# A change to a kernel

A Trainium2 kernel in raw Bass. Each change is traced through the code before it is run; then its result is given, and at the end why.

## The inputs

From the reference program:

~~~python
D_MODEL = 1024
BATCH = 1
SEQ = 256
DEPTH = 1
D_MIX = D_MODEL
HEAD_DIM = 64
D_ATTN = D_MIX // 2
N_Q_HEADS = D_ATTN // HEAD_DIM
N_KV_HEADS = 2
Q_PER_KV = N_Q_HEADS // N_KV_HEADS
WINDOW = 128
BLOCK = WINDOW
D_SSM = D_MIX - D_ATTN
SSM_GROUP = 16
N_SSM_GROUPS = D_SSM // SSM_GROUP
STATE = 64
D_KV = N_KV_HEADS * HEAD_DIM
D_IN = D_ATTN + 2 * D_KV + D_SSM
D_FF = ((8 * D_MODEL // 3 + 127) // 128) * 128
N_MOD = 9
EPS = 1e-6
DEPTH_2 = 2
RMS_EPS = 1e-6
D_FF_2 = 2816
MACARON_WEIGHT = 0.5
N_EVEN = (DEPTH_2 + 1) // 2
N_ODD = DEPTH_2 // 2
POOL_WIDTH = D_MODEL // 2
POOL_GROUPS = 4
POOL_GROUP_DIM = POOL_WIDTH // POOL_GROUPS
POOL_WINDOWS = (2, 4, 8, 16)
HYENA_WIDTH = D_MODEL // 2
HYENA_ORDER = 2
HYENA_SHORT_CONV = 3
HYENA_POS_DIM = 33
HYENA_FILTER_HIDDEN = 64
HYENA_FAST_DECAY_PCT = 0.3
HYENA_SLOW_DECAY_PCT = 1.5
HYENA_DECAY_TARGET = 1e-2
EVEN_IN_WIDTH = POOL_WIDTH + (HYENA_ORDER + 1) * HYENA_WIDTH
EVEN_OUT_WIDTH = POOL_WIDTH + HYENA_WIDTH
def setup_inputs(seed=0):
    out = dict(first_inputs(seed))
    for name, value in second_inputs(seed + 1).items():
        if name != "x":
            out[name + "_2"] = value
    return out
def setup_inputs(seed=0):
    import zlib
    import numpy as np
    out = dict(_drawn_inputs(seed))
    spreads = {}
    factors = {'g_pre_ff1': 3.622,
     'g_post_ff1': 4.798,
     'ssm_a_re': 8.0,
     'ssm_log_step': 2.886,
     'ssm_b_re': 3.159,
     'ssm_b_im': 3.277,
     'ssm_c_re': 3.066,
     'ssm_c_im': 3.217,
     'ssm_b_glu': 8.0,
     'g_attn_out': 2.694,
     'g_ssm_out': 3.086,
     'g_pre_ff2': 3.872,
     'g_post_ff2': 5.959,
     'pool_scale_2': 3.084,
     'mla_q_norm_g_2': 8.0,
     'mla_kv_norm_g_2': 8.0}
    for name, (base, spread) in spreads.items():
        noise = np.random.default_rng([zlib.crc32(name.encode()), seed]).standard_normal(out[name].shape)
        drawn = base * np.exp(spread * noise) if base else spread * noise
        out[name] = __import__('jax').numpy.asarray(drawn.astype(out[name].dtype))
    for name, factor in factors.items():
        out[name] = (out[name] * factor).astype(out[name].dtype)
    return out
~~~

## The kernel

This version passes the check below. Parts that the changes do not touch are left out, as marked.

~~~python
import math
from contextlib import ExitStack
import numpy as np
import concourse.bass as bass
from concourse import mybir
F32 = mybir.dt.float32
F32R = mybir.dt.float32r
I32 = mybir.dt.int32
ALU = mybir.AluOpType
ACT = mybir.ActivationFunctionType
AX = mybir.AxisListType
P = 128
D = 1024
KT = D // P
SEQ = 256
MT = SEQ // P
# ... lines 17 to 19 left out
RING = 6
# ... lines 21 to 26 left out
ADA_RING = 5
ADA_MIDDLE = (2, 3, 4, 6, 7)
ADA_FIRST = 2 * KT
# ... lines 30 to 43 left out
COLS = {}
# ... lines 45 to 59 left out
def build_program(nc, panels, ada, cols, rows, sinks, ssm_mats, skip, tables, pool_mats, rope, near,
                  pool_w, decay, mlp_w, feats, x_in, out, spectrum, last_stage):
    ctx = ExitStack()
    with ctx:
# ... lines 64 to 67 left out
        X = sb("X", [P, MT, D])
# ... lines 69 to 76 left out
        ident = sb("ident", [P, P])
        ones = sb("ones", [P, P])
        mods = sb("mods", [P, 6, KT])
# ... lines 80 to 84 left out
        def region(at, *shape):
            size = int(np.prod(shape))
            assert at + size <= ARENA, (at, shape)
            v = arena[:, at:at + size]
            if len(shape) == 2:
                return v.rearrange("p (a b) -> p a b", b=shape[1])
            if len(shape) == 3:
                return v.rearrange("p (a b c) -> p a b c", b=shape[1], c=shape[2])
            return v
        gated_sum = region(0, MT, D)
# ... lines 95 to 101 stand in the diff
        ada_ring = region(6144, ADA_RING, D)
        gate_row = region(11264, D)
# ... lines 104 to 115 left out
        def col(name, i=0, n=1):
            at, _ = COLS[name]
            return C[:, at + i:at + i + n]
        bank = [ctx.enter_context(nc.psum_tensor(f"bank{i}", [P, 512], F32)) for i in range(8)]
        raw_loaded = [sem(f"raw_loaded{i}") for i in range(RING)]
        ada_loaded = [sem(f"ada_loaded{i}") for i in range(ADA_RING)]
# ... lines 122 to 124 left out
        ada_used = sem("ada_used")
# ... lines 126 to 138 left out
        def split_hi(act, g0, i=0):
            slot = g0 % RING
            act.wait_ge(raw_loaded[slot], 16 * (g0 // RING + 1) + 16 * i)
            if g0 >= RING:
                act.wait_ge(panel_used, g0 - (RING - 1) + RING * i)
            act.activation(w_hi[:, slot, :], raw[:, slot, :], ACT.Copy).then_inc(hi_ready, 1)
        def split_lo(dve, g0, i=0):
            slot = g0 % RING
# ... lines 147 to 149 left out
        def act_panels(act, first, n):
            for g in range(first, min(first + n, TOTAL)):
                split_hi(act, g)
# ... lines 153 to 161 left out
        def channel_product(pe, out_ap, g0, i=0, k_tiles=KT, at=0, k0=0, used=True, norm=None):
            slot = g0 % RING
# ... lines 164 to 174 left out
        def token_quarter(pe, g0, q, xh, xl, start, stop):
            slot, m, w = g0 % RING, q // 2, quarter(q)
# ... lines 177 to 206 left out
        diag_done = sem("diag_done")
        turned = sem("turned")
# ... lines 209 to 213 left out
        diag = sb("diag", [P, MT, P])
# ... lines 215 to 225 left out
        def norm_scalars(n):
            if n in (0, 1, 2):
                return pre_scale[:, n, :], mods[:, 2 * n, :]
            at, _ = COLS["norm_g"]
            return C[:, at + (n - 3) * KT:at + (n - 2) * KT], None
        def mean_square(act, q, source, at):
            return act.activation(squares[:, q, :], source, ACT.Square, scale=D ** -0.5,
                                  accum_out=stat[:, at + q:at + q + 1])
        def quarter(q):
# ... lines 235 to 241 stand in the diff
                    act.wait_ge(x_done, 4 * (n - 1) + i + 1)
                mean_square(act, q, X[:, q // 2, quarter(q)], SS).then_inc(square_done, 1)
        def turned_out(n, k):
            b, half = (4 + k % 4, k // 4) if plain(n) else (4 + k // 2, k % 2)
            return bank[b][:, half * SEQ:(half + 1) * SEQ]
        def of_channel(n, k):
            return KT * n + (k if plain(n) else k | 1) + 1
        def norm_act_rest(act, n):
            sc, sh = norm_scalars(n)
            for k in range(KT):
                act.wait_ge(turned, of_channel(n, k))
                act.activation(h_hi[:, k, :], turned_out(n, k), ACT.Identity, scale=sc[:, k:k + 1],
                               bias=0.0 if sh is None else sh[:, k:k + 1]).then_inc(h_hi_done, 1)
# ... lines 255 to 268 left out
        def row_act(act, n):
            act.wait_ge(row_product, rows_before(n) + 1)
            act.activation(rstd_row[:, :], row_bank(n)[:, 0:SEQ], ACT.Copy).then_inc(row_done, 1)
        def row_bank(n):
            return bank[3 if STAGES[n][0] == "ffn" else 6]
        def row_pe(pe, n):
            pe.wait_ge(diag_done, 2 * n + 2)
# ... lines 276 to 283 left out
        def diag_dve(dve, n):
            for m in range(MT):
                dve.wait_ge(rstd_done, 2 * n + m + 1)
                dve.tensor_scalar(diag[:, m, :], ident[:, :], stat[:, RS + m:RS + m + 1], None,
                                  ALU.mult).then_inc(diag_done, 1)
        def half_dve(dve, order):
            order(dve.tensor_scalar(stat[:, HALF_RS:HALF_RS + 2], stat[:, RS:RS + 2], 0.5, None, ALU.mult))
        def low_dve(dve, n, order, lo=0, hi=KT):
            sc, sh = norm_scalars(n)
            for k in range(lo, hi):
                dve.wait_ge(h_hi_done, of_channel(n, k))
                ps = turned_out(n, k)
                hi_part = h_hi[:, k, :].bitcast(F32)
                if sh is None:
# ... lines 298 to 305 left out
            return 4 * (n - 1) + by_quarter(n - 1).index(2 * m + half) + 1
        def turn_pe(pe, n, k, m):
# ... lines 308 to 313 stand in the diff
                    pe.wait_ge(x_done, added(n, 0, m))
                    for k in range(4):
# ... lines 316 to 318 left out
                for k in range(4):
                    pe.wait_ge(h_lo_done, KT * n + k + 1)
                    first(k)
# ... lines 322 to 324 left out
                for k in range(4, KT):
                    pe.wait_ge(h_lo_done, KT * n + k + 1)
# ... lines 327 to 339 stand in the diff
        silu_done = sem("silu_done")
        hidden_done = sem("hidden_done")
# ... lines 342 to 355 left out
        def ffn_pe(pe, n):
# ... lines 357 to 378 left out
            def tiles(lo, hi):
                with pe.Fori(lo, hi) as i:
                    up(2, i)
# ... lines 382 to 389 stand in the diff
                near_map_pe(pe)
                tiles(4, 5)
# ... lines 392 to 411 left out
        def ffn_act(act, n):
            base, s0, at = FIRST[("ffn", n)], FT * n, STAGES.index(("ffn", n))
            def hidden(f, i=0):
                if plain(at):
                    act.wait_ge(gate_scaled, gates_before(n) + f + 1 + 2 * i)
                    act.activation(ffn_buf[:, f % 2, :], gate_buf[:, f % 2, :],
                                   ACT.Silu).then_inc(silu_done, 1)
                else:
                    act.wait_ge(panel_used, base + (3 * f + 1 if f else 2) + RING * i)
                    act.activation(ffn_buf[:, f % 2, :], gate_out(at, f), ACT.Silu).then_inc(silu_done, 1)
                act.wait_ge(hidden_done, s0 + f + 1 + 2 * i)
                act.activation(f_hi[:, f % 2, :], ffn_buf[:, 2 + f % 2, :],
                               ACT.Copy).then_inc(f_hi_done, 1)
# ... lines 425 to 454 left out
        def ffn_dve(dve, n, order):
# ... lines 456 to 476 left out
            def tiles(lo, hi, middle=False, late=False):
                with dve.Fori(lo, hi) as i:
                    for f in (2, 3):
# ... lines 480 to 485 left out
                        elif late and f == 3:
                            hidden(f, i, between=lambda: ada_add_late(dve, i))
# ... lines 488 to 493 stand in the diff
            if n == 0:
# ... lines 495 to 548 left out
        def boundary_dve(dve, kind, n, at, order):
# ... lines 550 to 560 left out
            if plain(at + 1):
# ... lines 562 to 564 left out
                diag_dve(dve, at + 1)
# ... lines 566 to 568 left out
        c_ready = sem("c_ready")
        x_loaded = sem("x_loaded")
        small_loaded = sem("small_loaded")
# ... lines 572 to 576 left out
        column_sums = sem("column_sums")
        mods_done = sem("mods_done")
        gate_sums = sem("gate_sums")
        c_act = stat[:, 16:16 + KT]
        def ada_multiply_add(dve, a, dst, src, c):
# ... lines 582 to 595 stand in the diff
            dve.wait_ge(gate_1_loaded, 16 * (ADA_RING if k < ADA_RING else KT))
            ada_multiply_add(dve, ADA_GATE_1 + k, acc_gate_1, ada_ring[:, slot, :], c_act[:, k:k + 1])
        def ada_add_middle(dve, c, i):
            a = ADA_FIRST + c
            slot = a % ADA_RING
            dve.wait_ge(ada_loaded[slot], 16 * (a // ADA_RING + 1) + 16 * i)
            c_k = c_act.rearrange("p (k o) -> p k o", o=1)[:, i, :]
            ada_multiply_add(dve, a + ADA_RING * i, acc[:, c, :], ada_ring[:, slot, :], c_k)
        def ada_add_late(dve, i):
            dve.wait_ge(late_loaded, 16 + 16 * i)
            c = c_act.rearrange("p (k o) -> p k o", o=1)
            ada_multiply_add(dve, ADA_GATE_2 + i, acc_gate_2, late_panel, c[:, i, :])
        def sum_columns(pe, part, to, at):
            mm = None
            for k in range(KT):
# ... lines 611 to 625 stand in the diff
        def gate_pe(pe, r, part, banks, second_wait=None):
            pe.wait_ge(ada_used, (ADA_GATE_1, ADA_GATE_2, ADA_GATE_2 + KT)[r])
# ... lines 628 to 639 left out
        def ada_middle_pe(pe):
            pe.wait_ge(ada_used, ADA_GATE_1)
            pe.wait_ge(map_evacuated, INPUT_MAP)
            for j in range(4):
# ... lines 644 to 650 stand in the diff
            order(dve.scalar_tensor_tensor(out=pre_scale[:, 1, :], in0=mods[:, 3, :], scalar=1.0,
                                           in1=col("g_pre", 8, 8), op0=ALU.add, op1=ALU.mult))
            dve.scalar_tensor_tensor(out=pre_scale[:, 2, :], in0=mods[:, 5, :], scalar=1.0,
                                     in1=col("g_pre", 16, 8), op0=ALU.add,
                                     op1=ALU.mult).then_inc(mods_done, 1)
            gate_dve(dve, 0, (7, 6), order)
        def start_gate(pool, order, dst, r):
            order(pool.memset(dst, 0.0))
            pool.dma_start(dst[0:1, :], rows[r:r + 1, :]).then_inc(acc_ready, 16)
        def load_gain(pool, r):
            pool.dma_start(gate_row, rows[3 + r:4 + r, :].partition_broadcast(P)).then_inc(
                gain_loaded, 16)
        def ada_middle_pool(pool, order):
            pool.wait_ge(h_lo_done, KT)
            order(pool.memset(acc[:, 1:, :], 0.0))
            start_gate(pool, order, acc[:, 0, :], 0)
        def load_gate_1(pool, lo, hi):
            for k in range(lo, hi):
                a = ADA_GATE_1 + k
                pool.wait_ge(ada_used, a - (ADA_RING - 1))
                pool.dma_start(ada_ring[:, a % ADA_RING, :], ada[a]).then_inc(gate_1_loaded, 16)
# ... lines 672 to 676 left out
        def gate_2_pool(pool, order):
# ... lines 678 to 680 left out
            with pool.Fori(0, KT) as i:
                pool.wait_ge(ada_used, ADA_GATE_2 + i)
# ... lines 683 to 695 left out
        def round_off(dve, order, arg, k, turns, hi, lo):
            order(dve.tensor_scalar(k, arg, turns, MAGIC, ALU.mult, ALU.add))
# ... lines 698 to 711 stand in the diff
            order(dve.tensor_tensor(pr(XR), pr(DT), col("a_re", 0, 16), ALU.mult))
            order(dve.tensor_tensor(pr(YI), pr(DT), col("a_im", 0, 16), ALU.mult))
            round_off(dve, order, pr(YI), pr(T1), 1.0 / TWO_PI, TWO_PI_HI, TWO_PI_LO)
            dve.tensor_scalar(pr(YI), pr(YI), PI_BELOW, -PI_BELOW, ALU.min,
                              ALU.max).then_inc(angles_ready, 1)
        def params_rest_dve(dve, order):
            dve.wait_ge(angles_done, 3)
            order(dve.tensor_scalar(pr(REC), pr(TANH), -1.0, 1.0, ALU.mult, ALU.add))
            order(dve.reciprocal(pr(REC), pr(REC)))
            order(dve.scalar_tensor_tensor(out=pr(RAD), in0=pr(TANH), scalar=1.0, in1=pr(REC),
                                           op0=ALU.add, op1=ALU.mult))
            order(dve.scalar_tensor_tensor(out=pr(EM1), in0=pr(TANH), scalar=2.0, in1=pr(REC),
                                           op0=ALU.mult, op1=ALU.mult))
            order(dve.scalar_tensor_tensor(out=pr(COSM1), in0=pr(SINH), scalar=-2.0, in1=pr(SINH),
                                           op0=ALU.mult, op1=ALU.mult))
            order(dve.tensor_scalar(pr(COS), pr(COSM1), 1.0, None, ALU.add))
            order(dve.tensor_tensor(pr(LR), pr(EM1), pr(COS), ALU.mult))
            order(dve.tensor_tensor(pr(LR), pr(LR), pr(COSM1), ALU.add))
            order(dve.tensor_tensor(pr(LI), pr(RAD), pr(SIN), ALU.mult))
            are, aim = col("a_re", 0, 16), col("a_im", 0, 16)
            order(dve.tensor_tensor(pr(T0), are, are, ALU.mult))
            order(dve.tensor_tensor(pr(T1), aim, aim, ALU.mult))
            order(dve.tensor_tensor(pr(INV), pr(T0), pr(T1), ALU.add))
            order(dve.reciprocal(pr(INV), pr(INV)))
            order(dve.tensor_tensor(pr(T0), pr(LR), are, ALU.mult))
            order(dve.tensor_tensor(pr(T1), pr(LI), aim, ALU.mult))
            order(dve.tensor_tensor(pr(T0), pr(T0), pr(T1), ALU.add))
            order(dve.tensor_tensor(pr(CR), pr(T0), pr(INV), ALU.mult))
            order(dve.tensor_tensor(pr(T0), pr(LI), are, ALU.mult))
            order(dve.tensor_tensor(pr(T1), pr(LR), aim, ALU.mult))
            order(dve.tensor_tensor(pr(T0), pr(T0), pr(T1), ALU.subtract))
            dve.tensor_tensor(pr(CI), pr(T0), pr(INV), ALU.mult).then_inc(params_done, 1)
        def params_act(act):
            act.wait_ge(angles_ready, 1)
            act.activation(pr(SIN), pr(YI), ACT.Sin).then_inc(angles_done, 1)
            act.activation(pr(SINH), pr(YI), ACT.Sin, scale=0.5).then_inc(angles_done, 1)
        def params_rest_act(act):
            act.activation(pr(TANH), pr(XR), ACT.Tanh, scale=0.5).then_inc(angles_done, 1)
# ... lines 750 to 763 left out
        def tables_pool(pool, order):
            pool.wait_ge(params_done, 1)
            pool.wait_ge(spectrum_stored, 32)
# ... lines 767 to 815 left out
        def widen_act(act, to, source, j):
            for part in range(2):
                for g in range(2):
                    out = to[:, part, :, :].rearrange("p s (j g c) -> p s j g c", g=2, c=16)[:, :, :, g, :]
                    name = "minus_mask_n" if part and j else "mask_n"
                    act.activation(out, source[part].rearrange("p s (j c) -> p s j c", c=16), ACT.Copy,
                                   scale=col(name, g)).then_inc(map_evacuated, 1)
# ... lines 823 to 851 left out
        def input_map_act(act, part):
            for r in range(4):
                n = 4 * part + r
                act.wait_ge(map_in_psum, n + 2)
                act.activation(input_map[:, part, 4 * r:4 * r + 4, :].rearrange("p s n -> p (s n)"),
                               bank[6 + n % 2][:, :], ACT.Copy).then_inc(map_evacuated, 1)
# ... lines 858 to 860 left out
        spec_loaded = sem("spec_loaded")
        decay_loaded = sem("decay_loaded")
# ... lines 863 to 866 left out
        decay_done = sem("decay_done")
        taps_done = sem("taps_done")
        tap_squares = sem("tap_squares")
        tap_sums = sem("tap_sums")
        filter_sums = sem("filter_sums")
# ... lines 872 to 875 left out
        spec_done = sem("spec_done")
        spectrum_stored = sem("spectrum_stored")
        dft = region(11264, 2, 2, SEQ)
        filter_out = region(14336, 2048)
        taps = region(16384, 4, 512)
        decays = region(18432, MT, 1024)
# ... lines 882 to 900 stand in the diff
                if layer:
# ... lines 902 to 933 stand in the diff
                                        col("sin_freq", layer)[0:64, :], ALU.add, ALU.mult))
# ... lines 935 to 948 stand in the diff
                    dve.wait_ge(taps_product, 4 * o + q + 1)
                    dve.wait_ge(decay_done, 2 * o + m + 1)
                    if o:
# ... lines 952 to 1011 stand in the diff
                if o:
# ... lines 1013 to 1016 left out
            def add_squares(o):
                pool.wait_ge(tap_squares, 4 * o + 4)
                order(pool.tensor_tensor(tap_sq[0], tap_sq[0], tap_sq[1], ALU.add))
                order(pool.tensor_tensor(tap_sq[2], tap_sq[2], tap_sq[3], ALU.add))
                pool.tensor_tensor(tap_sq[0], tap_sq[0], tap_sq[2], ALU.add).then_inc(squares_added, 1)
            def store(o):
                pool.wait_ge(spec_done, 4 * o + 4)
                pool.dma_start(spectrum[o], spec[:, :, :]).then_inc(spectrum_stored, 16)
            even(0)
            add_squares(0)
            even(1)
# ... lines 1028 to 1033 stand in the diff
                pool.tensor_tensor(f, f, stat[:, MINUS_HALF:MINUS_HALF + 4], ALU.pow).then_inc(filter_scaled, 1)
        u_t = region(4096, 4, SEQ)
# ... lines 1036 to 1232 left out
        def mix1_act(act, order):
# ... lines 1234 to 1246 left out
            act.activation(v_tok[:, :, :].rearrange("p m c -> p (m c)"), bank[4][:, 0:SEQ],
                           ACT.Copy).then_inc(v_ready, 1)
# ... lines 1249 to 1256 left out
            for b in range(2):
                act.activation(h_hi[:, 4 + 2 * b:6 + 2 * b, :], y32[:, 2 * b:2 * b + 2, :],
                               ACT.Copy).then_inc(y_hi, 1)
# ... lines 1260 to 1269 left out
            for head in range(8):
# ... lines 1271 to 1273 left out
                act.activation(p_turned[:, head % 2, :], bank[4 + head % 2][:, 0:384],
                               ACT.Copy).then_inc(p_evac, 1)
# ... lines 1276 to 1279 left out
            for n in range(4):
                act.wait_ge(panel_used, M1 + 11 + n // 2)
                act.activation(gate_in[:, n, :], bank[6 + n // 2][:, (n % 2) * SEQ:(n % 2 + 1) * SEQ],
                               ACT.Sigmoid, bias=col("b_glu", n)).then_inc(sig_done, 1)
            for k in range(4):
                act.wait_ge(attn_turned, k // 2 + 1)
                act.activation(h32[:, k, :], bank[4 + k // 2][:, (k % 2) * SEQ:(k % 2 + 1) * SEQ],
                               ACT.Copy, scale=col("g_attn", k)).then_inc(m_evac, 1)
            for b in range(2):
                act.wait_ge(m_evac, 2 * b + 2)
                act.activation(h_hi[:, 2 * b:2 * b + 2, :], h32[:, 2 * b:2 * b + 2, :],
                               ACT.Copy).then_inc(m_hi, 1)
# ... lines 1292 to 1296 left out
            for b in range(2, 4):
                act.wait_ge(m_evac, 2 * b + 2)
                act.activation(h_hi[:, 2 * b:2 * b + 2, :], h32[:, 2 * b:2 * b + 2, :],
                               ACT.Copy).then_inc(m_hi, 1)
# ... lines 1301 to 1304 left out
        def mix1_pool(pool, order):
            gate_1_pool(pool, order)
            pool.dma_start(sink_row, sinks.partition_broadcast(P)).then_inc(near_loaded, 16)
# ... lines 1308 to 1359 left out
        def mix1_dve(dve, order):
# ... lines 1361 to 1365 left out
            dve.wait_ge(ada_used, ADA_GATE_2)
# ... lines 1367 to 1572 left out
        def mix2_act(act, order):
# ... lines 1574 to 1586 left out
            def bias(o):
                for c in range(4):
                    act.wait_ge(*((z_done, c + 1) if o else (conv_done, c + 1)))
                    act.activation(z_bias[:, c, :], conv[:, c, :], ACT.Copy,
                                   scale=col("bias", 4 * o + c)).then_inc(z_biased, 1)
# ... lines 1592 to 1598 left out
            for j in range(12):
                split_hi(act, M2 + 7 + j)
                centre(j)
                if j == 4:
                    for b in range(2):
                        act.wait_ge(averages_done, b + 1)
                        act.activation(averaged[:, 2 * b:2 * b + 2, :].rearrange("p g t -> p (g t)"),
                                       bank[6 + b][:, :], ACT.Copy).then_inc(averages_evac, 1)
# ... lines 1607 to 1610 left out
                if j == 9:
                    for g in range(4):
                        act.wait_ge(grouped_done, g // 2 + 1)
                        act.activation(h32[:, g, :], bank[6 + g // 2][:, (g % 2) * SEQ:(g % 2 + 1) * SEQ],
                                       ACT.Copy, scale=col("pool_scale", g)).then_inc(m2_evac, 1)
# ... lines 1616 to 1626 left out
        def mix2_dve(dve, order):
# ... lines 1628 to 1631 left out
            def taps_of(j):
                dve.wait_ge(conv_centre, j + 1)
                tile = (j + 8) % 12
                src, dst = part[:, j % 2, :], conv[:, j, :]
# ... lines 1636 to 1841 left out
        def mix3_act(act, order):
# ... lines 1843 to 1848 left out
            for n in range(3):
                act.activation(latent_g[:, n, :], bank[n // 2][:, SEQ * (n % 2):SEQ * (n % 2) + SEQ],
                               ACT.Copy, scale=col("q_g", n) if n < 2 else col("kv_g")).then_inc(
# ... lines 1852 to 1854 left out
            act.activation(h_hi[:, 0:3, :], latent[:, :, :], ACT.Copy).then_inc(latent_hi, 1)
            act_panels(act, M3 + 6, 4)
            for b in range(4):
                act.wait_ge(panel_used, M3 + 5 + b // 2)
                order(act.activation(by_head(q_rows, b, 0), of_bank(b, 0), ACT.Copy))
                act.activation(by_head(q_rows, b, 1), of_bank(b, 1), ACT.Copy).then_inc(q_evac, 1)
# ... lines 1861 to 1870 left out
            for half in range(2):
                act.activation(values[:, 0, 512 * half:512 * half + 512], bank[half][:, :],
                               ACT.Copy).then_inc(kv_act, 1)
# ... lines 1874 to 1885 left out
            for b in range(4):
                act.wait_ge(attended_turned, b + 1)
                act.activation(h_hi[:, 2 * b:2 * b + 2, :].rearrange("p k t -> p (k t)"),
                               bank[4 + b][:, :], ACT.Copy).then_inc(m3_hi, 1)
# ... lines 1890 to 1980 left out
        final_row = region(13824, D)
        final = region(0, MT, D)
        @block.sync
        def _(sp):
            def load_panel(g0, i=0):
                slot = g0 % RING
                if g0 >= RING:
                    sp.wait_ge(lo_ready, g0 - (RING - 1) + RING * i)
                sp.dma_start(raw[:, slot, :], panels[g0 + RING * i]).then_inc(raw_loaded[slot], 16)
            def load_ada(a, i=0):
                slot = a % ADA_RING
                if a >= ADA_RING:
# ... lines 1993 to 1998 stand in the diff
            for g in range(8):
                load_panel(g)
            with sp.Fori(0, KT) as i:
                for half, chunks in enumerate(((0, 1), (2, 3, 4))):
                    for j in range(3):
                        load_panel(8 + 3 * half + j, i)
                    for c in chunks:
                        load_ada(ADA_FIRST + c, i)
            done, total = 8 + KT * RING, min(last_panel(*stages[-1]) + 3, TOTAL)
            turns = (total - done) // RING
            if turns:
                with sp.Fori(0, turns) as i:
# ... lines 2011 to 2015 left out
        def _(pool):
            order = Order(pool, pool_order)
            pool.memset(ones[:, :], 1.0).then_inc(const_ready, 1)
            pool.memset(stat[:, MINUS_HALF:MINUS_HALF + 4], -0.5).then_inc(const_ready, 1)
# ... lines 2020 to 2026 stand in the diff
                if kind == "mix1":
# ... lines 2028 to 2039 left out
                if at == 7:
                    pool.dma_start(final_row, rows[6:7, :].partition_broadcast(P)).then_inc(final_loaded, 16)
# ... lines 2042 to 2044 left out
            pool.wait_ge(out_stored, 32)
# ... lines 2046 to 2064 stand in the diff
                elif kind == "mix1":
                    mix1_act(act, order)
# ... lines 2067 to 2071 left out
                    add_act(act, kind, n, at)
                norm_act(act, at + 1)
# ... lines 2074 to 2092 stand in the diff
                    ffn_dve(dve, n, order)
                elif kind == "mix1":
# ... lines 2095 to 2102 left out
            for m in range(MT):
                dve.wait_ge(rstd_done, 2 * last + m + 1)
                dve.scalar_tensor_tensor(out=final[:, m, :], in0=X[:, m, :],
                                         scalar=stat[:, RS + m:RS + m + 1], in1=final_row[:, :],
                                         op0=ALU.mult, op1=ALU.mult).then_inc(final_done, 1)
# ... lines 2108 to 2116 stand in the diff
                elif kind == "mix1":
                    mix1_pe(pe)
# ... lines 2119 to 2123 left out
def stream_of_panels(a):
# ... lines 2125 to 2129 left out
    def ffn(gate, up, down):
        g, u, d = columns(gate), columns(up), down.reshape(FT, P, D)
        order = [g[0], u[0]]
# ... lines 2133 to 2188 left out
    for (name, v), (key, (_, n)) in zip(parts, COLS.items()):
        assert name == key and v.shape == (P, n), (name, v.shape, n)
    return np.concatenate([v for _, v in parts], 1)
def shape_constants():
# ... lines 2193 to 2197 left out
    for w in (2, 4, 8, 16):
        lo = np.clip(t - w // 2, 0, SEQ)
        hi = np.clip(t - w // 2 + w, 0, SEQ)
# ... lines 2201 to 2220 left out
def lay_out(a):
# ... lines 2222 to 2225 left out
    b_ada = a["b_ada"].reshape(9, D)
# ... lines 2227 to 2232 left out
    mlp_w = np.zeros((64, 2240), np.float32)
# ... lines 2234 to 2258 left out
~~~

## The check

Each version is built for the chip and then run in the instruction-level simulator with its race detector on. The run must end, and the outputs must be finite and agree with the reference within bounds. A version can fail by a data race, a semaphore race, a deadlock, NaN or inf, wrong values, a read of memory that it has not written, or a refusal by the build. The simulator fills memory that was never written with NaN and refuses most reads of bytes that still belong to an earlier tile. The race detector takes semaphore waits and drains, with what follows from them, as order. Queue order serves between TensorE's matmuls and transposes, except in the row-tile case below; on another engine it does not order a compute instruction's write after an earlier compute instruction's read, whatever the distance. It also counts as data races, when nothing orders them, two engines on one PSUM bank and 32-partition quadrant, reads included; two matmuls from different row tiles of one tiling mode into one bank and quadrant; and two Pool instructions in which different Q7 cores both read or both write the same 16 partitions, the cores being counted from each operand's start partition. A wait on an engine's compute instruction covers its earlier compute instructions. Most reads of SBUF or PSUM bytes last written under another tensor's name are refused, padding included.

## Change 1, to the kernel above

~~~diff
--- before.py
+++ after.py
@@ -95,7 +95,6 @@
         h32 = region(2048, KT, SEQ)
         squares = region(2048, 4, 512)
         acc = region(0, len(ADA_MIDDLE), D)
-        acc0 = region(4096, 2, D)
         acc_gate_1 = region(0, D)
         acc_gate_2 = region(4096, D)
         late_panel = region(5120, D)
@@ -235,7 +234,7 @@
             return slice((q % 2) * 512, (q % 2) * 512 + 512)
         def norm_act_squares(act, n, lo=0, hi=4):
             if n == 0:
-                act.wait_ge(x_loaded, 16)
+                act.wait_ge(x_loaded, 32)
             for i in range(lo, hi):
                 q = by_quarter(n - 1)[i]
                 if n:
@@ -308,6 +307,14 @@
             tr = pe.transpose(turned_out(n, k)[:, m * P:(m + 1) * P], X[:, m, k * P:(k + 1) * P], ident[:, :])
             if m == MT - 1:
                 tr.then_inc(turned, 1)
+        def norm_turn_pe(pe, n):
+            for m in range(MT):
+                pe.wait_ge(diag_done, 2 * n + m + 1)
+                for k in range(KT):
+                    mm = pe.matmul(turned_out(n, k)[:, m * P:(m + 1) * P], X[:, m, k * P:(k + 1) * P],
+                                   diag[:, m, :], start=True, stop=True)
+                    if m == MT - 1:
+                        mm.then_inc(turned, 1)
         def norm_pe(pe, n, first):
             if plain(n):
                 for m in range(MT):
@@ -327,13 +334,8 @@
                     first(k)
                 row_pe(pe, n)
                 return
-            for m in range(MT):
-                pe.wait_ge(diag_done, 2 * n + m + 1)
-                for k in range(KT):
-                    mm = pe.matmul(turned_out(n, k)[:, m * P:(m + 1) * P], X[:, m, k * P:(k + 1) * P],
-                                   diag[:, m, :], start=True, stop=True)
-                    if m == MT - 1:
-                        mm.then_inc(turned, 1)
+            if n:
+                norm_turn_pe(pe, n)
             for k in range(KT):
                 pe.wait_ge(h_lo_done, KT * n + k + 1)
                 first(k)
@@ -382,8 +384,14 @@
                     down(1, i)
                     up(3, i)
                     down(2, i)
+            if n == 0:
+                pe.wait_ge(spec_done, 8)
             norm_pe(pe, at, first_up)
+            if n == 0:
+                filter_sums_pe(pe, 1)
             up(1)
+            if n == 0:
+                pe.wait_ge(filter_sums, 1)
             down(0, start=True)
             if n == 0:
                 tiles(0, 4)
@@ -488,6 +496,9 @@
                         else:
                             hidden(f, i)
             dve_panels(dve, base + 3, 2)
+            if n == 0:
+                params_rest_dve(dve, order)
+                filter_sums_dve(dve)
             hidden(0)
             dve_panels(dve, base + 5, 3)
             hidden(1)
@@ -582,14 +593,6 @@
             dve.wait_ge(ada_used, a)
             dve.scalar_tensor_tensor(out=dst, in0=src, scalar=c, in1=dst, op0=ALU.mult,
                                      op1=ALU.add).then_inc(ada_used, 1)
-        def ada_add(dve, a, dst):
-            slot, k = a % ADA_RING, a % KT
-            dve.wait_ge(ada_loaded[slot], 16 * (a // ADA_RING + 1))
-            if k == 0:
-                dve.tensor_scalar(dst, ada_ring[:, slot, :], c_act[:, 0:1], None,
-                                  ALU.mult).then_inc(ada_used, 1)
-            else:
-                ada_multiply_add(dve, a, dst, ada_ring[:, slot, :], c_act[:, k:k + 1])
         def ada_add_gate_1(dve, k):
             a = ADA_GATE_1 + k
             slot = a % ADA_RING
@@ -611,15 +614,24 @@
                 mm = pe.matmul(bank[to][:, at + k:at + k + 1], part[:, k * P:(k + 1) * P],
                                ones[:, 0:1], start=True, stop=True)
             return mm
-        def ada_first_pe(pe):
-            for c in range(2):
-                pe.wait_ge(ada_used, 8 * c + 8)
-                sum_columns(pe, acc0[:, c, :], 7, 8 * c).then_inc(column_sums, 1)
+        def ada_first_pe(pe, lo, hi):
+            for a in range(lo, hi):
+                slot, c, k = a % ADA_RING, a // KT, a % KT
+                pe.wait_ge(ada_loaded[slot], 16 * (a // ADA_RING + 1))
+                if a == 0:
+                    pe.wait_ge(c_ready, 1)
+                for j in range(KT):
+                    at = KT * (KT * c + j) + k
+                    mm = pe.matmul(bank[6][:, at:at + 1], ada_ring[:, slot, j * P:(j + 1) * P],
+                                   c_act[:, k:k + 1], start=True, stop=True)
+                mm.then_inc(ada_used, 1)
         def ada_first_dve(dve, order):
-            dve.wait_ge(column_sums, 2)
-            for j in range(2):
-                order(dve.tensor_tensor(mods[:, j, :], bank[7][:, 8 * j:8 * j + 8],
-                                        col("b_ada", 8 * j, 8), ALU.add))
+            dve.wait_ge(ada_used, ADA_FIRST)
+            order(dve.tensor_reduce(mods[:, 0:2, :].rearrange("p c j -> p (c j)"),
+                                    bank[6][:, 0:ADA_FIRST * KT].rearrange("p (n k) -> p n k", k=KT),
+                                    AX.X, ALU.add))
+            first = mods[:, 0:2, :].rearrange("p c j -> p (c j)")
+            order(dve.tensor_tensor(first, first, col("b_ada", 0, 16), ALU.add))
             dve.scalar_tensor_tensor(out=pre_scale[:, 0, :], in0=mods[:, 1, :], scalar=1.0,
                                      in1=col("g_pre", 0, 8), op0=ALU.add,
                                      op1=ALU.mult).then_inc(mods_done, 1)
@@ -644,7 +656,7 @@
                 sum_columns(pe, acc[:, 1 + j, :], 6, 8 * j).then_inc(column_sums, 1)
             gate_pe(pe, 0, acc[:, 0, :], (7, 6), second_wait=(mods_done, 2))
         def ada_middle_dve(dve, order):
-            dve.wait_ge(column_sums, 6)
+            dve.wait_ge(column_sums, 4)
             for j in range(4):
                 order(dve.tensor_tensor(mods[:, 2 + j, :], bank[6][:, 8 * j:8 * j + 8],
                                         col("b_ada", 8 * ADA_MIDDLE[1 + j], 8), ALU.add))
@@ -698,14 +710,16 @@
             order(dve.tensor_scalar(k, k, -MAGIC, None, ALU.add))
             order(dve.scalar_tensor_tensor(out=arg, in0=k, scalar=-hi, in1=arg, op0=ALU.mult, op1=ALU.add))
             order(dve.scalar_tensor_tensor(out=arg, in0=k, scalar=-lo, in1=arg, op0=ALU.mult, op1=ALU.add))
-        def params_dve(dve, order):
+        def params_dve_0(dve, order):
             order(dve.tensor_copy(pr(T0), col("log_step", 0, 16)))
             round_off(dve, order, pr(T0), pr(T1), 1.0 / math.log(2.0), LN2_HI, LN2_LO)
             order(dve.tensor_scalar(pr(T2), pr(T0), 1.0 / 40320, None, ALU.mult))
+        def params_dve_1(dve, order):
             for n in (7, 6, 5, 4, 3, 2, 1):
                 order(dve.scalar_tensor_tensor(out=pr(T2), in0=pr(T2), scalar=1.0 / math.factorial(n),
                                                in1=pr(T0), op0=ALU.add, op1=ALU.mult))
             order(dve.tensor_scalar(pr(T1), pr(T1), -126.0, 127.0, ALU.max, ALU.min))
+        def params_dve_2(dve, order):
             order(dve.tensor_scalar(pr(DT).bitcast(I32), pr(T1), 127.0, 8388608.0, ALU.add, ALU.mult))
             order(dve.scalar_tensor_tensor(out=pr(DT), in0=pr(T2), scalar=1.0, in1=pr(DT),
                                            op0=ALU.add, op1=ALU.mult))
@@ -882,19 +896,22 @@
         eo = region(20480, 4, 512)
         spec = region(22528, 4, 512)
         filter_scale = stat[:, 48:56]
-        tap_sq = [region(at, 512) for at in (24576, 25088, 25600, 1024)]
-        decay_rows = region(0, 1024)
+        tap_sq = [region(at, 512) for at in (24576, 0, 512, 1024)]
+        decay_rows = region(0, 2, 1024)
+        later_decays = region(4096, MT, 1024)
         mlp = region(13312, 1024)
         feat_t, mlp_ws = mlp[0:33, 0:256], mlp[0:64, 256:448]
         mlp_h, mlp_k = mlp[0:64, 448:704], mlp[0:64, 704:960]
         def filter_sums_pe(pe, o):
             pe.wait_ge(squares_added, o + 1)
+            if o == 0:
+                pe.wait_ge(spec_done, 3)
             for c in range(4):
-                mm = pe.matmul(bank[6][:, 4 * o + c:4 * o + c + 1], tap_sq[0][:, c * P:(c + 1) * P],
+                mm = pe.matmul(bank[3][:, 4 * o + c:4 * o + c + 1], tap_sq[0][:, c * P:(c + 1) * P],
                                ones[:, 0:1], start=True, stop=True)
             mm.then_inc(tap_sums, 1)
         TAP_BANKS = ((0, 1, 2, 3), (4, 5, 7, 0))
-        SPEC_BANKS = (1, 2, 3, 0)
+        SPEC_BANKS = ((1, 2, 3, 0), (0, 1, 2, 0))
         def spectrum_pe(pe):
             pe.wait_ge(spec_loaded, 16 * 2)
             for layer in range(3):
@@ -902,32 +919,43 @@
                     pe.wait_ge(mlp_sin, layer)
                     pe.matmul(bank[7][0:64, 0:SEQ], mlp[0:64, 256 + 64 * layer:320 + 64 * layer],
                               mlp_h, start=True, stop=True).then_inc(mlp_product, 1)
+                    ada_first_pe(pe, 3 * layer - 1, 3 * layer + 2)
                 else:
                     pe.matmul(bank[7][0:64, 0:SEQ], mlp[0:33, 256:320], feat_t,
                               start=True, stop=True).then_inc(mlp_product, 1)
+                    ada_first_pe(pe, 0, 2)
             pe.wait_ge(mlp_sin, 3)
             pe.wait_ge(spec_loaded, 16 * 5)
             for o in range(2):
                 for q in range(4):
                     m, d = q // 2, q % 2
                     if (o, q) == (1, 3):
+                        ada_first_pe(pe, 10, 13)
                         pe.wait_ge(taps_done, 1)
                     pe.matmul(bank[TAP_BANKS[o][q]][:, :], mlp_h[:, m * P:(m + 1) * P],
                               filter_out[0:64, o * 1024 + d * 512:o * 1024 + d * 512 + 512],
                               start=True, stop=True).then_inc(taps_product, 1)
+                if o == 0:
+                    ada_first_pe(pe, 8, 10)
             for o in range(2):
-                if o:
-                    filter_sums_pe(pe, 0)
                 pe.wait_ge(even_odd, 4 * o + 4)
                 for q in range(4):
-                    pe.wait_ge(*((spec_done, q + 1) if o else (taps_done, (2, 3, 4, 8)[q])))
+                    pe.wait_ge(*((spec_done, (4, 4, 4, 5)[q]) if o else (taps_done, (2, 3, 4, 8)[q])))
                     f, s = q // 2, q % 2
                     for m in range(MT):
-                        mm = pe.matmul(bank[SPEC_BANKS[q]][:, :], dft[:, s, m, f * P:(f + 1) * P],
+                        mm = pe.matmul(bank[SPEC_BANKS[o][q]][:, :], dft[:, s, m, f * P:(f + 1) * P],
                                        eo[:, 2 * m + s, :], start=m == 0, stop=m == MT - 1)
                     mm.then_inc(spec_product, 1)
-            filter_sums_pe(pe, 1)
-        def spectrum_dve(dve, order, spare):
+                    if o == 0 and q:
+                        ada_first_pe(pe, 12 + q, 13 + q)
+                if o == 0:
+                    pe.wait_ge(taps_done, 8)
+                    pe.wait_ge(mods_done, 1)
+                    norm_turn_pe(pe, 0)
+                    filter_sums_pe(pe, 0)
+        def spectrum_dve(dve, order):
+            params = (params_dve_0, params_dve_1, params_dve_2)
+            params_dve_0(dve, order)
             for layer in range(3):
                 dve.wait_ge(mlp_product, layer + 1)
                 order(dve.tensor_scalar(mlp_h, bank[7][0:64, 0:SEQ], col("mlp_b", layer)[0:64, :],
@@ -935,14 +963,9 @@
                 round_off(dve, order, mlp_h, mlp_k, 1.0 / TWO_PI, TWO_PI_HI, TWO_PI_LO)
                 dve.tensor_scalar(mlp_h, mlp_h, PI_BELOW, -PI_BELOW, ALU.min,
                                   ALU.max).then_inc(mlp_arg, 1)
-                if layer == 0:
-                    params_dve(dve, order)
-                    dve.wait_ge(c_ready, 1)
-                else:
-                    spare()
-            params_rest_dve(dve, order)
-            for _ in range(3):
-                spare()
+                if layer < 2:
+                    params[layer + 1](dve, order)
+            diag_dve(dve, 0)
             for o in range(2):
                 for q in range(4):
                     m, d = q // 2, q % 2
@@ -952,60 +975,61 @@
                         dve.wait_ge(even_odd, 4)
                         dve.wait_ge(tap_squares, 4)
                     ins = dve.tensor_tensor(taps[:, q, :], bank[TAP_BANKS[o][q]][:, :],
-                                            decays[:, m, d * 512:d * 512 + 512], ALU.mult)
+                                            (later_decays if o else decays)[:, m, d * 512:d * 512 + 512], ALU.mult)
                     if q == 1:
                         order(ins)
                         ins = dve.memset(taps[0:1, 1, :], 0.0)
                     ins.then_inc(taps_done, 1)
-                    if q == 1:
-                        spare()
-                for _ in range(3 * o):
-                    spare()
                 dve.wait_ge(taps_done, 4 * o + 4)
                 if o:
+                    ada_first_dve(dve, order)
                     dve.wait_ge(spec_product, 4)
                 for m in range(MT):
                     dve.tensor_tensor(eo[:, 2 * m + 1, :], taps[:, 2 * m, :], taps[:, 2 * m + 1, :],
                                       ALU.subtract).then_inc(even_odd, 1)
-                for _ in range(3):
-                    spare()
         def filter_sums_dve(dve):
             dve.wait_ge(tap_sums, 2)
-            dve.tensor_copy(filter_scale, bank[6][:, 0:8]).then_inc(filter_sums, 1)
+            dve.tensor_copy(filter_scale, bank[3][:, 0:8]).then_inc(filter_sums, 1)
+        def load_decay(act, o):
+            act.dma_start(decay_rows[:, o, :], decay[o:o + 1, :].partition_broadcast(P)).then_inc(
+                decay_loaded, 16)
         def spectrum_act(act, order):
+            def magnitudes(o):
+                act.wait_ge(decay_loaded, 16 * (o + 1))
+                if o == 0:
+                    load_decay(act, 1)
+                return act.activation(decay_rows[:, o, :], decay_rows[:, o, :], ACT.Abs)
             for layer in range(3):
                 act.wait_ge(mlp_arg, layer + 1)
                 then(act, act.activation(mlp_h, mlp_h, ACT.Sin), mlp_sin, layer + 1)
                 if layer == 0:
-                    params_act(act)
-            params_rest_act(act)
-            def decay_factors(o):
-                act.wait_ge(decay_loaded, 16 * (o + 1))
-                order(act.activation(decay_rows, decay_rows, ACT.Abs))
-                if o:
-                    act.wait_ge(taps_done, 4)
+                    magnitudes(0)
+                if layer == 1:
+                    order(magnitudes(1))
+            for o in range(2):
                 for m in range(MT):
                     at = COLS["neg_t"][0] + m
-                    act.activation(decays[:, m, :], decay_rows, ACT.Exp,
+                    act.activation((later_decays if o else decays)[:, m, :], decay_rows[:, o, :], ACT.Exp,
                                    scale=C[:, at:at + 1]).then_inc(decay_done, 1)
-            decay_factors(0)
-            act.wait_ge(decay_done, 2)
-            act.dma_start(decay_rows, decay[1:2, :].partition_broadcast(P)).then_inc(decay_loaded, 16)
-            for o in range(2):
-                if o:
-                    act.wait_ge(tap_sums, 1)
+            def squares_of(o):
                 for q in range(4):
-                    act.wait_ge(taps_done, 4 * o + q + 1)
+                    act.wait_ge(taps_done, 4 * o + q + 1 if q < 3 or o else 4)
                     act.activation(tap_sq[q], taps[:, q, :], ACT.Square).then_inc(tap_squares, 1)
-                if o == 0:
-                    decay_factors(1)
-            for o in range(2):
-                if o:
-                    act_panels(act, 0, 3)
-                    act.wait_ge(spectrum_stored, 16)
+            def copies(o):
                 for q in range(4):
                     act.wait_ge(spec_product, 4 * o + q + 1)
-                    act.activation(spec[:, q, :], bank[SPEC_BANKS[q]][:, :], ACT.Copy).then_inc(spec_done, 1)
+                    act.activation(spec[:, q, :], bank[SPEC_BANKS[o][q]][:, :], ACT.Copy).then_inc(spec_done, 1)
+            act.wait_ge(decay_done, 4)
+            squares_of(0)
+            params_act(act)
+            params_rest_act(act)
+            copies(0)
+            act_panels(act, 0, 3)
+            norm_act_rest(act, 0)
+            act.wait_ge(tap_sums, 1)
+            squares_of(1)
+            act.wait_ge(spectrum_stored, 16)
+            copies(1)
         def spectrum_pool(pool, order):
             def even(o):
                 pool.wait_ge(taps_done, 4 * o + 4)
@@ -1028,6 +1052,7 @@
             store(0)
             add_squares(1)
             store(1)
+            ada_middle_pool(pool, order)
             pool.wait_ge(filter_sums, 1)
             for o in range(2):
                 f = filter_scale[:, 4 * o:4 * o + 4]
@@ -1993,6 +2018,9 @@
                     sp.wait_ge(ada_used, a - (ADA_RING - 1) + ADA_RING * i)
                 sp.dma_start(ada_ring[:, slot, :], ada[a + ADA_RING * i]).then_inc(ada_loaded[slot], 16)
             sp.dma_start(C[:, :], cols).then_inc(small_loaded, 16)
+            sp.dma_start(feat_t, feats).then_inc(spec_loaded, 16)
+            sp.dma_start(mlp_ws, mlp_w[:, 0:192]).then_inc(spec_loaded, 16)
+            sp.dma_start(ident[:, :], tables[0]).then_inc(x_loaded, 16)
             sp.dma_start(X[:, :, :], x_in.rearrange("(m p) d -> p m d", p=P)).then_inc(x_loaded, 16)
             for a in range(ADA_FIRST):
                 load_ada(a)
@@ -2020,7 +2048,6 @@
             pool.wait_ge(const_ready, 2)
             norm_pool(pool, 0, order)
             spectrum_pool(pool, order)
-            ada_middle_pool(pool, order)
             tables_pool(pool, order)
             load_gate_1(pool, 0, ADA_RING)
             for at, (kind, n) in enumerate(stages):
@@ -2046,19 +2073,15 @@
         @block.scalar
         def _(act):
             order = Order(act, act_order)
-            act.dma_start(ident[:, :], tables[0]).then_inc(small_loaded, 16)
-            act.dma_start(feat_t, feats).then_inc(spec_loaded, 16)
-            act.dma_start(mlp_ws, mlp_w[:, 0:192]).then_inc(spec_loaded, 16)
-            act.wait_ge(small_loaded, 32)
-            act.activation(c_act, col("c", 0, 8), ACT.Silu).then_inc(c_ready, 1)
+            load_decay(act, 0)
             act.wait_ge(spec_loaded, 32)
             act.dma_start(filter_out[0:64, :], mlp_w[:, 192:2240]).then_inc(spec_loaded, 16)
             act.dma_start(dft[:, 0, :, :], pool_mats[4]).then_inc(spec_loaded, 16)
             act.dma_start(dft[:, 1, :, :], pool_mats[5]).then_inc(spec_loaded, 16)
-            act.dma_start(decay_rows, decay[0:1, :].partition_broadcast(P)).then_inc(decay_loaded, 16)
+            act.wait_ge(small_loaded, 16)
+            act.activation(c_act, col("c", 0, 8), ACT.Silu).then_inc(c_ready, 1)
             norm_act_squares(act, 0)
             spectrum_act(act, order)
-            norm_act_rest(act, 0)
             for at, (kind, n) in enumerate(stages):
                 if kind == "ffn":
                     ffn_act(act, n)
@@ -2074,19 +2097,9 @@
         @block.vector
         def _(dve):
             order = Order(dve, dve_order)
-            ada_next = iter(range(ADA_FIRST))
-            def spare():
-                a = next(ada_next, None)
-                if a is not None:
-                    ada_add(dve, a, acc0[:, a // KT, :])
-            dve.wait_ge(small_loaded, 32)
-            spectrum_dve(dve, order, spare)
-            for _ in range(ADA_FIRST):
-                spare()
+            dve.wait_ge(small_loaded, 16)
+            spectrum_dve(dve, order)
             dve_panels(dve, 0, 3)
-            filter_sums_dve(dve)
-            ada_first_dve(dve, order)
-            diag_dve(dve, 0)
             low_dve(dve, 0, order)
             for at, (kind, n) in enumerate(stages):
                 if kind == "ffn":
@@ -2108,9 +2121,8 @@
         @block.tensor
         def _(pe):
             pe.wait_ge(const_ready, 2)
-            pe.wait_ge(small_loaded, 32)
+            pe.wait_ge(small_loaded, 16)
             spectrum_pe(pe)
-            ada_first_pe(pe)
             for at, (kind, n) in enumerate(stages):
                 if kind == "ffn":
                     ffn_pe(pe, n)
~~~

### Trace

1. The hunks, in order.
- `acc0` (4096..6144) goes.
- The n = 0 squares wait for `x_loaded` 32.
- `norm_turn_pe` is split out of `norm_pe`, which skips it for n = 0.
- `ffn_pe` gains waits on `spec_done` 8 and `filter_sums` 1, with `filter_sums_pe(1)` between them.
- `ffn_dve` gains `params_rest_dve` and `filter_sums_dve`.
- `ada_add` (DVE) is replaced by PE matmuls into bank 6 columns 0..127, which increment `ada_used`; `ada_first_dve` reduces them.
- `column_sums` 6 becomes 4.
- `params_dve` is cut in three.
- `tap_sq` moves in the arena, `decay_rows` grows to two rows and `later_decays` is added; filter sums go to bank 3; `SPEC_BANKS` depends on o.
- The spectrum code is reordered on PE, DVE and ACT.
- `ada_middle_pool` moves before the `filter_sums` wait.
- `ident`, `feat_t` and `mlp_ws` load from SP; `small_loaded` waits become 16.

2. Loads. `small_loaded` now has one DMA, C, so 16 means that it landed. `x_loaded` has `ident` and X, and the printed wait takes the full 32, so no partial mix can satisfy it. `spec_loaded` gets 32 from SP. ACT waits for 32 before issuing three more, and PE waits for 32 and then 80. Does DVE read `ident` unguarded? `diag_dve(dve, 0)` waits for `rstd_done`, which follows the Pool's work on squares that ACT made after `x_loaded` 32. PE reads X only after `diag_done`. Both are covered.

3. The ada matmuls. The calls are (0,2), (2,5), (5,8), (8,10), (10,13), then 13, 14, 15: all of 0..15, once, ascending. For a = 0 the columns are 8j; for a = 9 (c=1, k=1) they are 64+8j+1; for a = 15 they end at 127. That fits the bank. `(n k)` with k = 8 sums over k for n = 8c+j, which matches `mods[:, 0:2, :]` and `col("b_ada", 0, 16)`. Each output is a single start/stop matmul, so cleared written-bits lose no data. `c_act` is guarded by `c_ready` at a = 0. For ring slot 0, a = 5 waits for `ada_loaded` 32, and SP loads it after `ada_used` 1. The last increments come from PE in order; DVE's first later add waits for `ada_used` at least a, so two engines' increments do not mix.

4. Can bank 6 collide? DVE reads it after `ada_used` 16, and PE next writes it in `norm_turn_pe(pe, 0)`, after `pe.wait_ge(mods_done, 1)`, whose increment follows the ordered reduce. Banks 4, 5 and 7 hold o = 1 taps; `taps_done` 8 precedes the same call. Bank 7's MLP reads precede `mlp_sin` 3.

5. Spectrum banks. For o = 0, banks 1, 2, 3, 0 wait for taps 2, 3, 4, 8. For o = 1, banks 0, 1, 2 wait for `spec_done` 4, and bank 0 again for 5, the copy of its first product. Filter sums in bank 3 wait for `spec_done` 3, which is the copy out of bank 3; o = 1 leaves that bank alone. Its columns 0..3 survive the later start flags on 4..7, because, as the Trainium skill says of PSUM, those clear bits and not data.

6. Is there a cycle?
- PE at o = 0, q = 3 wants `taps_done` 8. DVE reaches it on `even_odd` 4, `tap_squares` 4 and taps products 5..8, all issued earlier.
- DVE then waits for `ada_used` 16, supplied right after that q = 3 product.
- PE wants `mods_done` 1, which DVE gives without needing the turn. `filter_sums_pe(pe, 0)` needs `squares_added` 1, from ACT squares and the Pool.
- PE at o = 1 needs `even_odd` 8, then `spec_done` 5. ACT arrives there through panels 0..2, `norm_act_rest` (turned already), `tap_sums` 1, squares and `spectrum_stored` 16. The Pool stores after `even(1)`, whose taps exist.
- SP reaches the panels once `ada_used` is 11, before PE's tap matmul (1,3).
The chain advances everywhere.

7. Later waits. DVE in `ffn_dve` waits for `angles_done` 3, then `tap_sums` 2. PE supplies that after `norm_pe`, whose first products need the panels that DVE has already split. `filter_sums` then frees PE for `down`, and the Pool. `column_sums` now has only the four increments of `ada_middle_pe`, so 4 is right.

8. Arena words. `decay_rows` is 0..2048, `squares` 2048..4096, `later_decays` 4096..6144, `ada_ring` from 6144: no overlap. `tap_sq[1..3]` cover 0..1536, over `decay_rows`. ACT writes them after `act.wait_ge(decay_done, 4)`, so the Exp reads are over. The second decay DMA has its own row and is issued after `decay_loaded` 16, so neither count can be filled by the other. `magnitudes(0)` is not ordered by itself, but the ordered `magnitudes(1)` follows it, and a wait on that covers it before Exp reads row 0.

9. The Pool's memset. Could `acc[:, 1:, :]` (1024..5120) hit live data? `tap_sq[3]` was read by an ordered add, and `later_decays` was read before `taps_done` 8, which `even(1)` awaits. Then `acc[:, 0, :]` (0..1024) overlaps `tap_sq[2]`, read by the last add, which carries only `squares_added`. The preceding memset is wrapped in `order`, and its wait covers earlier Pool compute instructions, so the add is done. `tap_sq[0]` at 24576, which PE reads late, is outside all of this.

10. ACT's second squares overwrite `tap_sq` after `tap_sums` 1, which follows the Pool's first sum. Taps are overwritten after `even_odd` 4 and `tap_squares` 4. `spec` is rewritten after `spectrum_stored` 16. `norm_act_rest` reads `pre_scale` after `turned`, itself after `mods_done`.

11. Splitting the params keeps their order: pieces 0, 1, 2 run before the loop, after layer 0 and after layer 1, and `angles_ready` comes with the last. ACT's Sin and Tanh come after it. Where `pr` lives is left out.

12. The banks of `first_up` and `up(1)` are left out. `up(1)` stands before the `filter_sums` wait, so it must avoid bank 3. `row_bank` gives bank 3 to the row product of an ffn stage, and the added `spec_done` 8 guards banks 0..2 before `first_up`; both fit ups outside bank 3. The printed lines show no conflict.

13. Weighing up: no printed line yields a fault. The riskiest new access is the Pool's memset of `acc[:, 0, :]` over `tap_sq[2]`, closed by `order(pool.memset(acc[:, 1:, :], 0.0))`. The next is bank 3 held into the ffn, closed by `pe.wait_ge(filter_sums, 1)` as far as the printed lines go. Residual risk is a race or bank conflict in omitted lines. The forecast is a pass.

Verdict before the run: it passes the check (chance of passing: 83 in 100).

### Result

The version passed the check. It also gave the right result on a Trainium2 chip.

## Why change 1 passed

A near version failed with a semaphore race:

~~~text
SemaphoreRace: Activation (I-786) waits for semaphore $156 decay_loaded >= 16, which can be met by Activation (I-769) (incremented it to 16) and also by Activation (I-770) (incremented it to 32): on hardware the wait may pass after either.
~~~

From that version to this one:

~~~diff
--- before.py
+++ after.py
@@ -897,5 +897,5 @@
         spec = region(22528, 4, 512)
         filter_scale = stat[:, 48:56]
-        tap_sq = [region(at, 512) for at in (24576, 25088, 25600, 18432)]
+        tap_sq = [region(at, 512) for at in (24576, 0, 512, 1024)]
         decay_rows = region(0, 2, 1024)
         later_decays = region(4096, MT, 1024)
@@ -991,7 +991,12 @@
             dve.wait_ge(tap_sums, 2)
             dve.tensor_copy(filter_scale, bank[3][:, 0:8]).then_inc(filter_sums, 1)
+        def load_decay(act, o):
+            act.dma_start(decay_rows[:, o, :], decay[o:o + 1, :].partition_broadcast(P)).then_inc(
+                decay_loaded, 16)
         def spectrum_act(act, order):
             def magnitudes(o):
                 act.wait_ge(decay_loaded, 16 * (o + 1))
+                if o == 0:
+                    load_decay(act, 1)
                 return act.activation(decay_rows[:, o, :], decay_rows[:, o, :], ACT.Abs)
             for layer in range(3):
@@ -1015,4 +1020,5 @@
                     act.wait_ge(spec_product, 4 * o + q + 1)
                     act.activation(spec[:, q, :], bank[SPEC_BANKS[o][q]][:, :], ACT.Copy).then_inc(spec_done, 1)
+            act.wait_ge(decay_done, 4)
             squares_of(0)
             params_act(act)
@@ -2068,7 +2074,5 @@
         def _(act):
             order = Order(act, act_order)
-            for o in range(2):
-                act.dma_start(decay_rows[:, o, :], decay[o:o + 1, :].partition_broadcast(P)).then_inc(
-                    decay_loaded, 16)
+            load_decay(act, 0)
             act.wait_ge(spec_loaded, 32)
             act.dma_start(filter_out[0:64, :], mlp_w[:, 192:2240]).then_inc(spec_loaded, 16)
~~~

The near version broke at `decay_loaded`, one semaphore for two decay-row DMAs. The near version issued both at the start of the ACT block with `for o in range(2):`. Its message says that `decay_loaded >= 16` can be met by I-769 and also by I-770. These are likely the two DMAs, and I-786 likely the wait in `magnitudes(0)`. A pass of that wait need not mean that row 0 has landed, so `ACT.Abs` could read it early.

Here only `load_decay(act, 0)` is issued at the start. `load_decay(act, 1)` stands after `act.wait_ge(decay_loaded, 16 * (o + 1))` with o = 0. So at 16 only row 0's DMA can have counted, and 32 needs both.

The rule comes from the message, and the Trainium skill's DMA page agrees: two DMAs in flight on one semaphore can fill each other's count, because the later one's early engine completions also count. The row-1 load lands in `decay_rows[:, 1, :]`, so it touches nothing that `magnitudes(0)` reads. The passing run and the chip run agree with this. The near version on a chip: not run.

The trace in hindsight. Step 8 decided this part: it states that the second decay DMA is "issued after `decay_loaded` 16, so neither count can be filled by the other", which is exactly what the near version lacked. Step 13 ranked other accesses as riskier and did not name this one. Recounted: the ada calls cover 0..15 once, their columns end at 127, and slot 0's a = 5 waits for `ada_used` 1. Step 12 rested on left-out bank choices of `first_up` and `up(1)`, and step 11 left where `pr` lives open; the passing check settles both for the checker.

To carry over. When two DMAs count on one semaphore and a wait is for the first's count alone, check that the second's increment is ordered after that wait or after the first's full count; otherwise a wait for 16 may be met by the wrong transfer.
